# A change to a kernel

A Trainium2 kernel in Tile for eight cores. Each change is traced through the code before it is run; then its result is given, and at the end why.

## The inputs

From the reference program:

~~~python
D_MODEL = 1024
BATCH = 1
SEQ = 256
DEPTH = 2
GRID_W = 64
CTX_LEN = 256
D_CONV = D_MODEL // 4
CONV_K = 3
D_GMLP = D_MODEL // 4
GMLP_GROUPS = 4
GMLP_CHUNK = 128
HEAD_DIM = 64
N_HEADS = D_MODEL // 128
N_KV_HEADS = N_HEADS // 4
Q_PER_KV = N_HEADS // N_KV_HEADS
WINDOW = 128
ATT_BLOCK = 128
ROPE_BASE = 10000.0
N_BRANCH = 3
D_FF_DENSE = ((8 * D_MODEL // 3) + 255) // 256 * 256
N_EXPERTS = 8
TOP_K = 2
D_FF_EXPERT = 7 * D_MODEL // 2
N_DENSE = (DEPTH + 1) // 2
N_MOE = DEPTH // 2
EPS = 1e-6
NEG_INF = -1e30
OFF_CONV = 0
OFF_GMLP = OFF_CONV + 3 * D_CONV
OFF_Q = OFF_GMLP + 2 * D_GMLP
OFF_K = OFF_Q + N_HEADS * HEAD_DIM
OFF_V = OFF_K + N_KV_HEADS * HEAD_DIM
OFF_GATE = OFF_V + N_KV_HEADS * HEAD_DIM
D_IN = OFF_GATE + N_BRANCH * D_MODEL
KV_W = N_KV_HEADS * HEAD_DIM
kernel_name = "hybrid_parallel_conv_gmlp_swa_moe_dit"
_drawn_inputs = setup_float32
def setup_float32(seed: int = 0) -> dict:
    key = jax.random.key(0)
    ks = jax.random.split(key, 24)
    f32 = jnp.float32
    def nrm(k, shape, scale):
        return jax.random.normal(k, shape, f32) * scale
    D = D_MODEL
    return {
        "x": nrm(ks[0], (BATCH, SEQ, D), 1.0),
        "c": nrm(ks[1], (BATCH, D), 1.0),
        "ctx": nrm(ks[2], (BATCH, CTX_LEN, D), 1.0),
        "c_ctx": nrm(ks[3], (D,), 1.0),
        "w_mod": nrm(ks[4], (DEPTH, D, 6 * D), 0.5 * D ** -0.5),
        "b_mod": nrm(ks[5], (DEPTH, 6 * D), 0.01),
        "norm1_g": 1.0 + nrm(ks[6], (DEPTH, D), 0.05),
        "norm2_g": 1.0 + nrm(ks[7], (DEPTH, D), 0.05),
        "w_in": nrm(ks[8], (DEPTH, D, D_IN), D ** -0.5),
        "conv_w": nrm(ks[9], (DEPTH, CONV_K, D_CONV), CONV_K ** -0.5),
        "gmlp_ws": nrm(ks[10], (DEPTH, GMLP_GROUPS, GMLP_CHUNK, GMLP_CHUNK), GMLP_CHUNK ** -0.5),
        "gmlp_b": 1.0 + nrm(ks[11], (DEPTH, GMLP_GROUPS, GMLP_CHUNK), 0.05),
        "attn_sink": nrm(ks[12], (DEPTH, N_HEADS), 0.5),
        "w_br_conv": nrm(ks[13], (DEPTH, D_CONV, D), D_CONV ** -0.5),
        "w_br_gmlp": nrm(ks[14], (DEPTH, D_GMLP, D), D_GMLP ** -0.5),
        "w_br_attn": nrm(ks[15], (DEPTH, N_HEADS * HEAD_DIM, D), (N_HEADS * HEAD_DIM) ** -0.5),
        "w_out": nrm(ks[16], (DEPTH, D, D), D ** -0.5),
        "ffn_w_gu": nrm(ks[17], (N_DENSE, D, 2 * D_FF_DENSE), D ** -0.5),
        "ffn_w_d": nrm(ks[18], (N_DENSE, D_FF_DENSE, D), D_FF_DENSE ** -0.5),
        "moe_router": nrm(ks[19], (N_MOE, D, N_EXPERTS), D ** -0.5),
        "moe_w_gu": nrm(ks[20], (N_MOE, N_EXPERTS, D, 2 * D_FF_EXPERT), D ** -0.5),
        "moe_w_d": nrm(ks[21], (N_MOE, N_EXPERTS, D_FF_EXPERT, D), D_FF_EXPERT ** -0.5),
        "final_norm_g": 1.0 + nrm(ks[22], (D,), 0.05),
    }
def setup_float32(seed=0):
    import zlib
    import numpy as np
    out = dict(_drawn_inputs(seed))
    spreads = {}
    factors = {'ctx': 11.53, 'gmlp_b': 4.459, 'attn_sink': 50.546}
    for name, (base, spread) in spreads.items():
        noise = np.random.default_rng([zlib.crc32(name.encode()), seed]).standard_normal(out[name].shape)
        drawn = base * np.exp(spread * noise) if base else spread * noise
        out[name] = __import__('jax').numpy.asarray(drawn.astype(out[name].dtype))
    for name, factor in factors.items():
        out[name] = (out[name] * factor).astype(out[name].dtype)
    return out
def setup_inputs():
    return {k: jnp.asarray(v).astype(jnp.bfloat16) for k, v in setup_float32(0).items()}
~~~

## The kernel

This version passes the check below. Parts that the changes do not touch are left out, as marked.

~~~python
from contextlib import ExitStack
import numpy as np
from concourse import mybir
import concourse.bass as bass
from concourse.masks import make_identity
ALL = ("core_a", "core_b", "hbm")
BF = mybir.dt.bfloat16
F32 = mybir.dt.float32
U32 = mybir.dt.uint32
I32 = mybir.dt.int32
ALU = mybir.AluOpType
ACT = mybir.ActivationFunctionType
AX = mybir.AxisListType
G = [list(range(8))]
EPS = 1e-6
NE = 4
NEG = -1e30
def input_shard_spec():
    return {
        "w_mod": (None, None, ALL),
        "b_mod": (None, ALL),
        "norm2_g": (None, ALL),
# ... lines 23 to 47 left out
def kernel(tc, ins, outs):
    nc = tc.nc
    with ExitStack() as es:
        _body(nc, tc, ins, outs, es)
def _body(nc, tc, ins, outs, es):
    P = es.enter_context(tc.tile_pool(name="const", bufs=1))
    PS = es.enter_context(tc.psum_pool(name="ps", bufs=1))
    def ptile(shape, dt, name):
        return P.tile(shape, dt, name=name)
    ex = ExitStack()
    E_ = ex.enter_context(tc.tile_pool(name="early", bufs=1))
    W = ex.enter_context(tc.tile_pool(name="work", bufs=2))
    def etile(shape, dt, name):
        return E_.tile(shape, dt, name=name)
    def mm():
        return PS.tile([128, 512], F32, name="mm", tag="mm", bufs=5)
    def tp():
        return PS.tile([128, 1024], BF, name="tp", tag="tp", bufs=2)
    def sm():
        return PS.tile([128, 512], F32, name="sm", tag="sm", bufs=1)
    V, S, T = nc.vector, nc.scalar, nc.tensor
# ... lines 69 to 75 left out
    wmod = [E_.tile([128, 8, 768], BF, name="wmod0", tag="big", bufs=2), None]
# ... lines 77 to 106 left out
    def kc(l, off, w):
        return win[l, :, bass.ds(off, w)].rearrange("(k p) c -> p k c", p=128)
    LW = [{}, {}]
    def pieces(out, l, off, w, step):
        for k in range(0, 8, step):
            nc.sync.dma_start(out=out[:, k:k + step], in_=win[l, k * 128:(k + step) * 128, bass.ds(off, w)].rearrange("(k p) c -> p k c", p=128))
    def load_first(l, step):
# ... lines 114 to 116 left out
        else:
            lb = P.tile([128, 3, 8, 128], BF, name="lb", tag="acts1")
# ... lines 119 to 137 left out
    def load_second(l):
        d = LW[l]
        ga = (etile([128, 8, 384], BF, f"wga{l}") if l == 0 else P.tile([128, 8, 384], BF, name="wga1", tag="acts0"))[:]
        for j in range(3):
            pieces(ga[:, :, j * 128:j * 128 + 128], l, pid * 128 + (2048 + 1024 * j), 128, 2)
        br = etile([128, 8, 128], BF, f"wbrn{l}")
        nc.sync.dma_start(out=br[:, 0:2, :], in_=ins["w_br_conv"][l].rearrange("(k p) c -> p k c", p=128))
# ... lines 145 to 148 left out
        for k in range(0, 8, 2):
            nc.sync.dma_start(out=wo[:, k:k + 2, :], in_=ins["w_out"][l, k * 128:(k + 2) * 128].rearrange("(k p) c -> p k c", p=128))
        d.update(ga=ga, br=br, wo=wo)
    def prep_first(l):
        d = LW[l]
        sv = d["qk"].rearrange("p k (b two i) -> p (k b) two i", two=2, i=16)
        dv = d["rt"].rearrange("p k (b two i) -> p (k b) two i", two=2, i=16)
        V.tensor_copy(dv[:, :, 0, :], sv[:, :, 1, :])
        V.tensor_copy(dv[:, :, 1, :], sv[:, :, 0, :])
        skn = ptile([128, 1], F32, f"skn{l}")
        V.tensor_scalar_mul(skn[:], d["sk"][:], -1.0)
        skp = ptile([128, 1], F32, f"skp{l}")
        V.tensor_copy(skp[:], d["sk"][:])
        cwf = ptile([32, 3], F32, f"cwf{l}")
        V.tensor_copy(cwf[:], d["cw"][:])
        pt = tp()
        T.transpose(pt[:, 0:128], d["gw"][:], ident[:])
        gwt = ptile([128, 128], BF, f"gwt{l}")
        V.tensor_copy(gwt[:], pt[:, 0:128])
        cwd = ptile([32, 3, 32], BF, f"cwd{l}")
        for j in range(3):
            V.tensor_scalar_mul(cwd[:, j, :], ident[0:32, 0:32], cwf[:, j:j + 1])
        d.update(skn=skn, skp=skp, cwd=cwd, gwt=gwt)
    def prep_second(l):
        br = LW[l]["br"]
        wb = (etile if l == 0 else ptile)([128, 8, 128], BF, f"wbr{l}")
        for half in range(2):
            pm = mm()
            for j in range(4):
                a = half * 4 + j
                o = pm[:, j * 128:(j + 1) * 128]
                if a < 4:
                    for c2 in range(2):
                        T.matmul(o[64 * c2:64 * c2 + 64, :], lhsT=i32[:, a % 2, :], rhs=br[:, (a // 2) * 2 + c2, :], start=True, stop=True)
                else:
                    for c4 in range(4):
                        T.matmul(o[32 * c4:32 * c4 + 32, :], lhsT=i64[:, a - 4, :], rhs=br[:, 4 + c4, :], start=True, stop=True, skip_group_check=True)
            S.copy(wb[:, half * 4:half * 4 + 4, :], pm[:].rearrange("p (a c) -> p a c", a=4))
        LW[l]["wb"] = wb
    load_first(0, 8)
    xo = []
    for s in range(2):
        t = etile([128, 2, 128], BF, f"xo{s}")
        nc.sync.dma_start(out=t[:], in_=xsrc[s][:, bass.ds(pid * 128, 128)].rearrange("(t p) d -> p t d", p=128))
        xo.append(t)
    load_second(0)
    bufs = {}
# ... lines 196 to 199 left out
        bufs[n] = phys[b]
    for n in ("m0", "m1", "gst0", "gst1"):
        bufs[n] = phys[n] = ptile([128, 8, 24 if n == "gst0" else 12], F32, n)
    for n in ("st10", "st11", "st20", "st21", "st3", "st4"):
        bufs[n] = phys[n] = ptile([128, 8, 2], F32, n)
    cc = es.enter_context(tc.collective(replica_groups=G, shared_outs=[b[:] for b in phys.values()], sems=len(bufs)))
    sems = dict(zip(bufs, cc.sems))
    def xch(name, src, **kw):
        inc = cc.remote_dma_broadcast_einops(bufs[name][:], src, remote_sem=sems[name], **kw)
        cc.wait_inc(sems[name], inc, acquire=[bufs[name][:]])
        return bufs[name]
    AG = dict(repeat="R p f -> S p R f")
    A2A = dict(rearrange="R p S f -> S p R f")
    def rsqrt(v, n, name, mid=()):
        y = ptile([128, n], F32, f"rstd{name}")
        nc.gpsimd.tensor_tensor(out=y[:], in0=v, in1=nhalf[:, 0:n], op=ALU.pow)
        for f in mid:
            f()
        return y
# ... lines 219 to 234 left out
    ET = mybir.EngineType
    order = es.enter_context(ExitStack())
    order.enter_context(tc.manual_schedule(engines={ET.PE, ET.Activation, ET.DVE, ET.Pool}))
    sil = W.tile([16, 128], F32, name="sil")
# ... lines 239 to 247 left out
    M = [None, None]
    own = [None, None]
    SH = [None, None]
    def ada(l):
        pm = sm()
        for j in range(6):
            for k in range(8):
                T.matmul(pm[:, j * 2:j * 2 + 2], lhsT=wmod[l][:, k, j * 128:(j + 1) * 128], rhs=cTv[:, k, :], start=(k == 0), stop=(k == 7))
        mo = ptile([128, 6, 2], F32, f"mown{l}")
        b = cols[:, 16 + 6 * l:22 + 6 * l]
        for w in range(2):
            V.tensor_add(mo[:, :, w], pm[:, 0:12].rearrange("p (j w) -> p j w", w=2)[:, :, w], b)
        buf = xch(f"m{l}", mo[:].rearrange("p j w -> p (j w)"), **AG)
        M[l] = buf[:].rearrange("p r (j w) -> p (r j) w", w=2)
    def ada_tail(l):
        o = ptile([128, 6, 2], F32, f"own{l}")
        src = M[l].rearrange("p (a d) w -> p a d w", d=8)[:, :, bass.ds(pid, 1), :]
        nc.sync.dma_start(out=o[:].rearrange("p a (o w) -> p a o w", o=1), in_=src)
        own[l] = o
        shb = ptile([128, 2, 8, 2], BF, f"shb{l}")
        for i in range(2):
            V.tensor_copy(shb[:, i], M[l][:, i * 24:i * 24 + 8, :])
        SH[l] = shb
# ... lines 271 to 273 left out
    ssq = W.tile([128, 4], F32, name="ssq")
    junk = E_.tile([128, 2, 1024], BF, name="junk")
# ... lines 276 to 278 left out
    vv = W.tile([128, 4], F32, name="vv")
# ... lines 280 to 287 left out
    def turn(s, hk):
        pt = mm()
        ptv = pt[:].bitcast(BF).rearrange("p (k n) -> p k n", k=4)
        for k in range(4):
            for t in range(2):
                kk = hk * 4 + k
                T.transpose(ptv[:, k, t * 128:(t + 1) * 128], xin[s][:, t, kk * 128:(kk + 1) * 128], ident[:])
        return ptv
    def settle(s, hk, ptv):
        for k in range(4):
            kk = hk * 4 + k
            if hk:
                S.activation(h[s][:, kk, :], ptv[:, k, :], ACT.Identity, scale=a1[:, s, kk:kk + 1], bias=M[0][:, kk, s:s + 1])
            else:
                V.tensor_scalar(h[s][:, kk, :], ptv[:, k, :], a1[:, s, kk:kk + 1], M[0][:, kk, s:s + 1], ALU.mult, ALU.add)
# ... lines 303 to 310 left out
    def proj(ps, wt, hh, n=256, c0=0, c1=128, bias=None):
        for k in range(8):
            T.matmul(ps, lhsT=wt[:, k, c0:c1], rhs=hh[:, k, 0:n], start=(k == 0), stop=(k == 7 and bias is None))
        if bias is not None:
            T.matmul(ps, lhsT=bias[0][:, bias[2] + c0:bias[2] + c1], rhs=bias[1][:], start=False, stop=True)
    kT, vS = {}, {}
    gstat = {}
# ... lines 318 to 333 left out
    def first_shift(s, ps, full, srow, brow):
        pq, pv, pc = ps
        for j in range(2 if s == 0 else 1):
            T.matmul(pq[:, j * 256:(j + 1) * 256], lhsT=brow[:, j * 128:(j + 1) * 128], rhs=srow, start=False, stop=True, skip_group_check=True)
        nv = 96 if full else 64
        for t in range(2):
            T.matmul(pv[:, t * 128:t * 128 + nv], lhsT=srow[:, t * 128:(t + 1) * 128], rhs=brow[:, 256:256 + nv], start=False, stop=True, skip_group_check=True)
        if full:
            T.matmul(pc[:, 0:256], lhsT=brow[:, 352:480], rhs=srow, start=False, stop=True, skip_group_check=True)
    kT, vS, qT, yS, uS, vgS, gstat, gA = {}, {}, {}, {}, {}, {}, {}, {}
    def take_qk(l, s, pq, rb=None):
        nm = f"{l}{s}"
        q = W.tile([64, 256], BF, name="q", tag="q")
        k_ = ptile([64, 256], BF, f"kT{nm}")
        if s == 0:
            tb = tab
            if rb is not None:
                tb = W.tile([128, 2, 256], F32, name="tabr")
                V.tensor_mul(tb[:], tab[:], rb.unsqueeze(1).to_broadcast([128, 2, 256]))
            t1 = W.tile([128, 2, 256], F32, name="t1")
            V.tensor_mul(t1[:], pq[:].rearrange("p (j n) -> p j n", j=2), tb[:])
            V.tensor_add(q[:], t1[0:64, 0, :], t1[0:64, 1, :])
            V.tensor_add(k_[:], t1[64:128, 0, :], t1[64:128, 1, :])
        elif rb is not None:
            V.tensor_mul(k_[:], pq[64:128, 0:256], rb[64:128, :])
        else:
            V.tensor_copy(q[:], pq[0:64, 0:256])
            S.copy(k_[:], pq[64:128, 0:256])
        qT[nm], kT[nm] = q, k_
    def take_v(l, s, pv, full, rs=None):
        nm = f"{l}{s}"
        v = ptile([128, 2, 64], BF, f"v{nm}")
        vg = W.tile([128, 2, 32], F32, name="vg", tag="vg") if l == 0 else ptile([128, 2, 32], F32, "vg1")
        pvv = pv[:].rearrange("p (t c) -> p t c", c=128)
        if rs is None:
            if full:
                S.activation(vg[:], pvv[:, 0:2, 64:96], ACT.Gelu_apprx_tanh)
            V.tensor_copy(v[:], pvv[:, 0:2, 0:64])
        else:
            for t in range(2):
                if full:
                    S.activation(vg[:, t, :], pvv[:, t, 64:96], ACT.Gelu_apprx_tanh, scale=rs[:, t:t + 1])
        vS[nm], vgS[nm] = v, vg
        if full:
            for t in range(2):
                V.bn_stats(gstat[l][:, s * 12 + t * 6:s * 12 + t * 6 + 6], vg[:, t, :])
        if rs is not None:
            for t in range(2):
                S.activation(v[:, t, :], pvv[:, t, 0:64], ACT.Copy, scale=rs[:, t:t + 1])
    CV = {}
    def take_cu(l, s, pc, rb=None, rb2=None):
        nm = f"{l}{s}"
        u = W.tile([64, 256], BF, name="u", tag="u") if rb is None else None
        hs = W.tile([32, 256], F32, name="hs")
        bg = W.tile([32, 256], F32, name="bg")
        ch = W.tile([32, 258], BF, name="ch")
# ... lines 390 to 401 left out
    def take_u(l, s, pc, rb):
        u = W.tile([64, 256], BF, name="u", tag="u")
        ut = W.tile([64, 256], F32, name="ut")
        V.tensor_mul(ut[32:64, :], pc[96:128, 0:256], rb[96:128, :])
        S.activation(u[32:64, :], ut[32:64, :], ACT.Gelu_apprx_tanh)
        uS[f"{l}{s}"] = u
    def branches(l, s):
        nm = f"{l}{s}"
        if nm not in yS:
            yS[nm] = (etile if l == 0 else ptile)([128, 256], BF, f"ys{nm}")
        return yS[nm]
    def conv(l, s):
        nm = f"{l}{s}"
        ch, bg = CV[nm]
        y = branches(l, s)
        pcv = mm()
        for j in range(3):
            T.matmul(pcv[0:32, 0:256], lhsT=LW[l]["cwd"][:, j, :], rhs=ch[:, j:j + 256], start=(j == 0), stop=(j == 2))
        V.tensor_mul(y[0:32, :], bg[:], pcv[0:32, 0:256])
    def gates_mm(l, s, hh, stop=True, parts=((0, 2), (2, 3))):
        pgs = []
        for j0, j1 in parts:
            pg = mm()
            for j in range(j0, j1):
                for k in range(8):
                    T.matmul(pg[:, (j - j0) * 256:(j - j0 + 1) * 256], lhsT=LW[l]["ga"][:, k, j * 128:(j + 1) * 128], rhs=hh[:, k, :], start=(k == 0 and (stop or j == j0)), stop=(stop and k == 7), skip_group_check=not stop)
            pgs.append(pg)
        return pgs
    def warm(n):
        pw = mm()
        for _ in range(n):
            T.matmul(pw[:, 0:256], lhsT=ident[:], rhs=iota[:], start=True, stop=True)
    def gates_shift(pgs, srow, brow):
        for j in range(3):
            T.matmul(pgs[j // 2][:, (j % 2) * 256:(j % 2 + 1) * 256], lhsT=brow[:, j * 128:j * 128 + 128], rhs=srow, start=False, stop=True, skip_group_check=True)
    def gates_act(l, s, pgs, rb=None):
        ga = (etile if l == 0 else ptile)([128, 3, 256], BF, f"ga{l}{s}")
        for (j0, j1), pg in zip(((0, 2), (2, 3)), pgs):
            n = j1 - j0
            src = pg[:, 0:n * 256].rearrange("p (j n) -> p j n", j=n)
            if rb is not None:
                gt = W.tile([128, 2, 256], F32, name="gt")
                V.tensor_mul(gt[:, 0:n, :], src, rb.unsqueeze(1).to_broadcast([128, n, 256]))
                src = gt[:, 0:n, :]
            S.activation(ga[:, j0:j1, :], src, ACT.Tanh, scale=0.5)
        gA[f"{l}{s}"] = ga
    GL = {}
    def gmlp_stats(l, n, mid=()):
        stv = bufs[f"gst{l}"][:].rearrange("p r (t c) -> p t r c", c=6)
        mv = W.tile([128, n, 2], F32, name="mv")
        for t in range(n):
            V.bn_aggr(mv[:, t, :], stv[:, t])
        ve = W.tile([128, n], F32, name="ve")
        V.tensor_scalar_add(ve[:], mv[:, :, 1], EPS)
        GL[l] = mv, rsqrt(ve[:], n, f"G{l}", mid)
    def gmlp_vn(l, s):
        mv, rs = GL[l]
        vn = W.tile([128, 2, 32], BF, name="vn")
        for t in range(2):
            c = s * 2 + t
            V.tensor_scalar(vn[:, t, :], vgS[f"{l}{s}"][:, t, :], mv[:, c, 0:1], rs[:, c:c + 1], ALU.subtract, ALU.mult)
        pg = sm()
        for t in range(2):
            T.matmul(pg[32:64, t * 128:(t + 1) * 128], lhsT=vn[:, t, :], rhs=LW[l]["gwt"][:], start=True, stop=True)
        return pg
    def gmlp_out(l, s, pg):
        nm = f"{l}{s}"
        sp = W.tile([64, 256], F32, name="sp")
        V.tensor_add(sp[32:64, :].rearrange("p (t n) -> p t n", t=2), pg[32:64, 0:256].rearrange("p (t n) -> p t n", t=2), LW[l]["gb"][32:64, :].unsqueeze(1).to_broadcast([32, 2, 128]))
        V.tensor_mul(yS[nm][32:64, :], sp[32:64, :], uS[nm][32:64, :])
    def scores(l, s, n):
        ps = mm()
        qs = qT[f"{l}{s}"][:, n * 128:(n + 1) * 128]
        if s == 0:
            mc = 128 if n == 0 else 0
            T.matmul(ps[:, 0:256], lhsT=qs, rhs=kT[f"{l}0"][:], start=True, stop=False, skip_group_check=True)
            T.matmul(ps[:, mc:mc + 128], lhsT=ident[:], rhs=msk[:, n, :], start=False, stop=True, skip_group_check=True)
            T.matmul(ps[:, 256:512], lhsT=qs, rhs=kT[f"{l}1"][:], start=True, stop=True, skip_group_check=True)
        else:
            T.matmul(ps[:, 0:256], lhsT=qs, rhs=kT[f"{l}1"][:], start=True, stop=True)
        return ps
    def smax_m(l, s, ps):
        w = 512 if s == 0 else 256
        mx = W.tile([128, 1], F32, name="mx", bufs=2)
        V.reduce_max(mx[:], ps[:, 0:w], axis=AX.X)
        nm_ = W.tile([128, 1], F32, name="nm", bufs=2)
        V.tensor_scalar(nm_[:], mx[:], -0.125, LW[l]["skn"][:, 0:1], ALU.mult, ALU.min)
        return ps, nm_, w
    def smax_e(l, x):
        ps, nm_, w = x
        p = W.tile([128, 512], BF, name="p", bufs=2)
        sm_ = W.tile([128, 1], F32, name="sme", bufs=2)
        es_ = W.tile([128, 1], F32, name="es", bufs=2)
        S.activation(es_[:], LW[l]["skp"][:], ACT.Exp, bias=nm_[:, 0:1])
        S.activation(p[:, 0:w], ps[:, 0:w], ACT.Exp, scale=0.125, bias=nm_[:, 0:1], accum_out=sm_[:])
        return p, sm_, es_, w
    def smax_a(l, s, ps):
        return smax_e(l, smax_m(l, s, ps))
    def smax_b(x):
        p, sm_, es_, w = x
        V.tensor_add(sm_[:], sm_[:], es_[:])
        iv = W.tile([128, 1], F32, name="iv", bufs=2)
        V.reciprocal(iv[:], sm_[:])
        pb = W.tile([128, 512], BF, name="pb", bufs=2)
        V.tensor_scalar_mul(pb[:, 0:w], p[:, 0:w], iv[:, 0:1])
        pt = tp()
        for j in range(w // 128):
            T.transpose(pt[:, j * 128:(j + 1) * 128], pb[:, j * 128:(j + 1) * 128], ident[:])
        return pt, w
    def av_a(x):
        pt, w = x
        pT = W.tile([128, 512], BF, name="pT", bufs=2)
        V.tensor_copy(pT[:, 0:w], pt[:, 0:w])
        return pT, w
    def av_b(l, s, n, x):
        pT, w = x
        nk = w // 128
        po = mm()
        vs = ([vS[f"{l}0"][:, 0, :], vS[f"{l}0"][:, 1, :]] if s == 0 else []) + [vS[f"{l}1"][:, 0, :], vS[f"{l}1"][:, 1, :]]
        for j in range(nk):
            T.matmul(po[64:128, 0:128], lhsT=vs[j], rhs=pT[:, j * 128:(j + 1) * 128], start=(j == 0), stop=(j == nk - 1))
        S.copy(branches(l, s)[64:128, n * 128:(n + 1) * 128], po[64:128, 0:128])
    def send_y(l, s):
        return xch(f"y{l}{s}", yS[f"{l}{s}"][:], repeat="R (a b) f -> S (R b) a f", sizes={"a": 8})
    def mixed(l, s):
        nm = f"{l}{s}"
        ya, ga = bufs["y" + nm], gA[nm]
        mix = P.tile([128, 256], BF, name="mx" + nm, tag=f"mx{s}")
        t = []
        for j, (a0, a1_) in enumerate(((0, 2), (2, 4), (4, 8))):
            pb = mm()
            for a in range(a0, a1_):
                T.matmul(pb[:, 0:256], lhsT=LW[l]["wb"][:, a, :], rhs=ya[:, a, :], start=(a == a0), stop=(a == a1_ - 1))
            m_ = W.tile([128, 256], F32, name=f"mg{j}")
            V.scalar_tensor_tensor(m_[:], ga[:, j, :], 1.0, pb[:, 0:256], ALU.add, ALU.mult)
            t.append(m_)
        V.tensor_add(t[0][:], t[0][:], t[1][:])
        V.tensor_add(mix[:], t[0][:], t[2][:])
        return xch(f"mix{nm}", mix[:], **AG)
    def wout(l, s):
        ma = bufs[f"mix{l}{s}"]
        po = mm()
        for k in range(8):
            T.matmul(po[:, 0:256], lhsT=LW[l]["wo"][:, k, :], rhs=ma[:, k, :], start=(k == 0), stop=(k == 7))
        return po
    def send_norm(x, a, tag, s):
        xt = P.tile([128, 256], BF, name=f"xs{tag}{s}", tag=f"xs{s or 0}", bufs=2)
        V.tensor_scalar_mul(xt[:], x[:], a)
        xch(f"xt{tag}{s}", xt[:], **AG)
        sq = W.tile([128, 256], BF, name="sq")
        S.activation(sq[:], x[:], ACT.Square)
        ps = sm()
        for t in range(2):
            T.matmul(ps[:, t:t + 1], lhsT=sq[:, t * 128:(t + 1) * 128], rhs=ones[:], start=True, stop=True)
        so = ptile([128, 2], F32, f"so{tag}{s}")
        V.tensor_copy(so[:], ps[:, 0:2])
        xch(f"st{tag}{s}", so[:], **AG)
    def recv_rstd(tag, s, mid=()):
        st = bufs[f"st{tag}{s}"]
        v = W.tile([128, 2], F32, name="v2")
        V.tensor_reduce(v[:], st[:].rearrange("p r t -> p t r"), axis=AX.X, op=ALU.add)
        V.tensor_scalar(v[:], v[:], 1.0 / 1024, EPS, ALU.mult, ALU.add)
        return rsqrt(v[:], 2, f"N{tag}{s}", mid), v
    def norm_a(tag, s, mid=()):
        rs, v = recv_rstd(tag, s, mid)
        sv = W.tile([128, 2, 2], BF, name="sv", bufs=2)
        V.memset(sv[:], 0.0)
        V.tensor_mul(sv[:, :, s], v[:], rs[:])
        dgs = []
        for t in range(2):
            dg = W.tile([128, 128], F32, name="dg", bufs=4)
            V.tensor_scalar_mul(dg[:], identf[:], rs[:, t:t + 1])
            dgs.append(dg)
        return rs, sv, dgs
    def norm_b(x, own_bufs=None):
        rs, sv, dgs = x
        pr = tp()
        for t in range(2):
            T.transpose(pr[0:2, t * 128:(t + 1) * 128], sv[:, t, :], ident[:])
        if own_bufs is None:
            srow, rb = W.tile([2, 256], BF, name="srow", bufs=2)[:], W.tile([128, 256], F32, name="rb", bufs=2)[:]
        else:
            rb, srow = own_bufs
        S.copy(srow, pr[0:2, 0:256])
        pb = sm()
        for t in range(2):
            T.matmul(pb[:, t * 128:(t + 1) * 128], lhsT=onesf[:], rhs=dgs[t][:], start=True, stop=True)
        S.copy(rb, pb[:, 0:256])
        return rs, rb, srow
    def brows(l, i, parts, name):
        w = sum(c for _, c in parts)
        out = (etile if l == 0 else ptile)([2, w], BF, name)
        o = 0
        for wt, c in parts:
            for c0 in range(0, c, 384):
                n = min(384, c - c0)
                pm = mm()
                for k in range(8):
                    T.matmul(pm[0:2, 0:n], lhsT=SH[l][:, i, k, :], rhs=wt[:, k, c0:c0 + n], start=(k == 0), stop=(k == 7))
                S.copy(out[:, o:o + n], pm[0:2, 0:n])
                o += n
        return out
    def gain(l, par, s, grow, name):
        a = ptile([128, 1], F32, name)
        V.scalar_tensor_tensor(a[:], own[l][:, par, s:s + 1], 1.0, cols[:, grow:grow + 1], ALU.add, ALU.mult)
        return a
    def halfgate(l, par, s, name, f=0.5):
        a = ptile([128, 1], F32, name)
        V.tensor_scalar_mul(a[:], own[l][:, par, s:s + 1], f)
        return a
    wgu = E_.tile([128, 8, 704], BF, name="wgu", tag="big", bufs=2)
    gsrc = ins["ffn_w_gu"][0]
    for j in range(2):
        for k in range(8):
            nc.sync.dma_start(out=wgu[:, k, j * 352:(j + 1) * 352], in_=gsrc[k * 128:(k + 1) * 128, bass.ds(pid * 352 + 2816 * j, 352)])
    wfd = etile([128, 3, 1024], BF, "wfd")
    dsrc = ins["ffn_w_d"][0]
    for k in range(3):
        n = 128 if k < 2 else 96
        for j in range(2):
            nc.sync.dma_start(out=wfd[0:n, k, j * 512:(j + 1) * 512], in_=dsrc[k * 128:k * 128 + n, j * 512:(j + 1) * 512])
    wmod[1] = E_.tile([128, 8, 768], BF, name="wmod1", tag="big", bufs=2)
    for k in range(8):
        for j in range(2):
            nc.sync.dma_start(out=wmod[1][:, k, j * 384:(j + 1) * 384], in_=ins["w_mod"][1, k * 128:(k + 1) * 128, j * 384:(j + 1) * 384])
    load_first(1, 4)
    load_second(1)
    rtr = ptile([128, 8, 8], BF, "rtr")
    nc.sync.dma_start(out=rtr[:], in_=ins["moe_router"][0].rearrange("(k p) e -> p k e", p=128))
    x1, x2 = [None, None], [None, None]
    gstat[0] = ptile([128, 24], F32, "gs0")
    f1 = first(0, 1, h[1], True)
    take_qk(0, 1, f1[0])
    take_v(0, 1, f1[1], True)
    f0 = first(0, 0, h[0], True)
    take_v(0, 0, f0[1], True)
    xch("gst0", gstat[0][:], **AG)
    take_cu(0, 1, f1[2])
    take_cu(0, 0, f0[2])
    take_qk(0, 0, f0[0])
    sc = [scores(0, 1, n) for n in range(2)]
    pg1 = gates_mm(0, 1, h[1])
    sa = [smax_a(0, 1, p) for p in sc]
    gmlp_stats(0, 4)
    conv(0, 1)
    conv(0, 0)
    sc0 = [scores(0, 0, n) for n in range(2)]
    sb = [smax_b(x) for x in sa]
    pg = gmlp_vn(0, 1)
    at = [av_a(x) for x in sb]
    for n in range(2):
        av_b(0, 1, n, at[n])
    gmlp_out(0, 1, pg)
    send_y(0, 1)
    sm0 = [smax_m(0, 0, sc0[n]) for n in range(2)]
    sa = [smax_e(0, x) for x in sm0]
    gates_act(0, 1, pg1)
    pg0 = gates_mm(0, 0, h[0], True, ((0, 2),))
    prep_second(0)
    mixed(0, 1)
    sb = [smax_b(x) for x in sa]
    pg = gmlp_vn(0, 0)
    at = [av_a(x) for x in sb]
    for n in range(2):
        av_b(0, 0, n, at[n])
    gmlp_out(0, 0, pg)
    send_y(0, 0)
    pg0 += gates_mm(0, 0, h[0], True, ((2, 3),))
    gates_act(0, 0, pg0)
    pt = tp()
    T.transpose(pt[:, 0:128], rows2[:], ident[:])
    V.tensor_copy(cols[:, 36:40], pt[:, 0:4])
    for s in (1, 0):
        pt = tp()
        for t in range(2):
            T.transpose(pt[:, t * 128:(t + 1) * 128], xo[s][:, t, :], ident[:])
        S.copy(x0T[s][:], pt[:, 0:256])
    FC = ((0, 128), (128, 256), (256, 352))
    def ffn_mm(s, i, stop=False):
        xt = bufs[f"xt1{s}"]
        f0, f1 = FC[i]
        pg = mm()
        for j in range(2):
            for k in range(8):
                T.matmul(pg[0:f1 - f0, j * 256:(j + 1) * 256], lhsT=wgu[:, k, 352 * j + f0:352 * j + f1], rhs=xt[:, k, :], start=(k == 0 and j == 0), stop=False, skip_group_check=True)
        return pg
    def ffn_act(s, i, pg, nrm, act):
        f0, f1 = FC[i]
        n = f1 - f0
        for j in range(2):
            T.matmul(pg[0:n, j * 256:(j + 1) * 256], lhsT=bf0[j][:, f0:f1], rhs=nrm[2], start=False, stop=True, skip_group_check=True)
        gu = W.tile([128, 2, 256], F32, name="gu")
        V.tensor_mul(gu[0:n], pg[0:n, :].rearrange("p (j n) -> p j n", j=2), nrm[1][0:n, :].unsqueeze(1).to_broadcast([n, 2, 256]))
        sg = W.tile([128, 256], F32, name="sg")
        S.activation(sg[0:n, :], gu[0:n, 0, :], ACT.Silu)
        V.tensor_mul(act[0:n, i, :], sg[0:n, :], gu[0:n, 1, :])
    def ffn_down(s, act):
        part = E_.tile([128, 8, 256], BF, name="part", bufs=2)
        for dd in range(4):
            pd = mm()
            for j in range(2):
                d = dd * 2 + j
                for i, (f0, f1) in enumerate(FC):
                    n = f1 - f0
                    T.matmul(pd[:, j * 256:(j + 1) * 256], lhsT=wfd[0:n, i, d * 128:(d + 1) * 128], rhs=act[0:n, i, :], start=(i == 0), stop=(i == 2))
            if dd % 2:
                V.tensor_copy(part[:, dd * 2:dd * 2 + 2, :], pd[:].rearrange("p (j n) -> p j n", j=2))
            else:
                S.copy(part[:, dd * 2:dd * 2 + 2, :], pd[:].rearrange("p (j n) -> p j n", j=2))
        xch(f"red{s}", part[:], **A2A)
    def res2(s):
        rd = bufs[f"red{s}"]
        pr = mm()
        for k in range(8):
            T.matmul(pr[:, 0:256], lhsT=ident[:], rhs=rd[:, k, :], start=(k == 0), stop=(k == 7))
        x2[s] = P.tile([128, 256], F32, name=f"x2{s}", tag="xr", bufs=4)
        V.scalar_tensor_tensor(x2[s][:], pr[:, 0:256], own[0][:, 5, s:s + 1], x1[s][:], ALU.mult, ALU.add)
        send_norm(x2[s], g2[s][:, 0:1], 2, s)
    def res1(s):
        po = wout(0, s)
        x1[s] = P.tile([128, 256], F32, name=f"x1{s}", tag="xr", bufs=4)
        V.scalar_tensor_tensor(x1[s][:], po[:, 0:256], hg[s][:, 0:1], x0T[s][:], ALU.mult, ALU.add)
        send_norm(x1[s], g1[s][:, 0:1], 1, s)
    hg = [halfgate(0, 2, s, f"hg0{s}") for s in range(2)]
    g1 = [gain(0, 4, s, 37, f"ga20{s}") for s in range(2)]
    res1(1)
    mixed(0, 0)
    bf0 = [brows(0, 1, [(wgu[:, :, j * 352:(j + 1) * 352], 352)], f"bf0{j}") for j in range(2)]
    res1(0)
    act1, act0 = W.tile([128, 3, 256], BF, name="act"), W.tile([128, 3, 256], BF, name="act")
    warm(12)
    p0 = ffn_mm(1, 0)
    na1 = norm_a(1, 1)
    na0 = norm_a(1, 0)
    p1 = ffn_mm(1, 1)
    n1 = norm_b(na1)
    ffn_act(1, 0, p0, n1, act1)
    ada(1)
    p2 = ffn_mm(1, 2)
    ffn_act(1, 1, p1, n1, act1)
    q0 = ffn_mm(0, 0)
    ffn_act(1, 2, p2, n1, act1)
    n0 = norm_b(na0)
    q1 = ffn_mm(0, 1)
    ffn_act(0, 0, q0, n0, act0)
    q2 = ffn_mm(0, 2)
    ffn_act(0, 1, q1, n0, act0)
    ffn_act(0, 2, q2, n0, act0)
    ffn_down(1, act1)
    ada_tail(1)
    g2 = [gain(1, 1, s, 36, f"ga11{s}") for s in range(2)]
    ffn_down(0, act0)
    prep_first(1)
    d1 = LW[1]
    res2(1)
    b1 = brows(1, 0, [(d1["qk"], 128), (d1["rt"], 128), (d1["vv"][:], 96), (d1["cu"], 128)], "b1")
    res2(0)
    prep_second(1)
    shx = E_.tile([128, 8, 128], BF, name="shx", bufs=1)
    V.tensor_copy(shx[:], SH[1][:, 1, :, 0:1].to_broadcast([128, 8, 128]))
    plb = sm()
    for k in range(8):
        T.matmul(plb[:, 0:8], lhsT=shx[:, k, :], rhs=rtr[:, k, :], start=(k == 0), stop=(k == 7))
    lgb = ptile([128, 8], F32, "lgb")
    S.copy(lgb[:], plb[:, 0:8])
    hot = ptile([128, 1], F32, "hot")
    S.activation(hot[:], ones[:], ACT.Gelu_apprx_tanh)
    hx = bufs["xt20"]
    gstat[1] = ptile([128, 12], F32, "gs1")
    keep = [(phys["bcB"][:, i:i + 2, :].rearrange("p a n -> p (a n)").bitcast(F32), phys["bcB"][0:2, i + 2, :]) for i in (0, 3)]
    nac = norm_a(2, 1)
    na = norm_a(2, 0)
    f0 = first(1, 0, hx, True, True)
    nx1 = norm_b(na, keep[0])
    first_shift(0, f0, True, nx1[2], b1)
    take_v(1, 0, f0[1], True, nx1[0])
    xch("gst1", gstat[1][:], **AG)
    nc1 = norm_b(nac, keep[1])
    b1g = brows(1, 0, [(d1["ga"], 384)], "b1g")
    ex.close()
    WB = es.enter_context(tc.tile_pool(name="wexpB", bufs=1, reuse_waits="tile"))
    wl = ExitStack()
    W = wl.enter_context(tc.tile_pool(name="workL", bufs=1, reuse_waits="tile"))
    quart = pid % 4
    WT = {}
    def load_gu(i, lo, hi, step):
        n = (hi - lo) * 128
        w_ = WB.tile([128, 8, 2, n], BF, name="we", tag=f"we{n}", bufs={256: 7, 384: 3}[n])
        src = ins["moe_w_gu"][0, i]
        for k in range(0, 8, step):
            for j in range(2):
                nc.sync.dma_start(out=w_[:, k:k + step, j, :], in_=src[k * 128:(k + step) * 128, bass.ds(quart * 896 + (j * 3584 + lo * 128), n)].rearrange("(k p) c -> p k c", p=128))
        for f in range(lo, hi):
            WT["g", i, f] = w_, (f - lo) * 128
    def load_d(i, step):
        w_ = WB.tile([128, 7, 1024], BF, name="wd", tag="wd", bufs=2)
        src = ins["moe_w_d"][0, i]
        for k in range(0, 7, step):
            n = min(step, 7 - k)
            if step == 1:
                for j in range(2):
                    nc.sync.dma_start(out=w_[:, k, j * 512:(j + 1) * 512], in_=src[k * 128:(k + 1) * 128, j * 512:(j + 1) * 512])
            else:
                nc.sync.dma_start(out=w_[:, k:k + n, :], in_=src[k * 128:(k + n) * 128, :].rearrange("(k p) c -> p k c", p=128))
        WT["d", i] = w_
    PARTS = ((0, 2), (2, 4), (4, 7))
    for i in range(2):
        for a, b in PARTS:
            load_gu(i, a, b, 2 if i == 0 and b - a == 2 else 1)
        if i == 0:
            load_d(i, 1)
    hg1 = halfgate(1, 2, 0, "hg1")
    g3 = gain(1, 4, 0, 38, "ga21")
    rb2 = W.tile([128, 256], F32, name="rb2")
    f1 = first(1, 1, bufs["xt21"], False, True)
    first_shift(1, f1, False, nc1[2], b1)
    take_u(1, 0, f0[2], nx1[1])
    take_qk(1, 0, f0[0], nx1[1])
    take_qk(1, 1, f1[0], nc1[1])
    pg0 = gates_mm(1, 0, hx, False, ((0, 2),))
    S.activation(rb2[:], nx1[1], ACT.Square)
    S.activation(hot[:], ones[:], ACT.Exp)
    sc0 = [scores(1, 0, n) for n in range(2)]
    take_v(1, 1, f1[1], False, nc1[0])
    sm0 = []
    gmlp_stats(1, 2, [lambda n=n: sm0.append(smax_m(1, 0, sc0[n])) for n in range(2)])
    sa = [smax_e(1, x) for x in sm0]
    pg = gmlp_vn(1, 0)
    sb = [smax_b(sa[0])]
    pg0 += gates_mm(1, 0, hx, False, ((2, 3),))
    sb.append(smax_b(sa[1]))
    at = [av_a(sb[0])]
    av_b(1, 0, 0, at[0])
    take_cu(1, 0, f0[2], nx1[1], rb2)
    at.append(av_a(sb[1]))
    conv(1, 0)
    av_b(1, 0, 1, at[1])
    gmlp_out(1, 0, pg)
    gates_shift(pg0, nx1[2], b1g)
    warm(8)
    send_y(1, 0)
    gates_act(1, 0, pg0, nx1[1])
    mixed(1, 0)
    warm(12)
    po = wout(1, 0)
    x3 = P.tile([128, 256], F32, name="x3", tag="xr", bufs=4)
    V.scalar_tensor_tensor(x3[:], po[:, 0:256], hg1[:, 0:1], x2[0][:], ALU.mult, ALU.add)
    def send3(x, a, tag):
        send_norm(x, a, tag, "")
    send3(x3, g3[:, 0:1], 3)
    after = ptile([1, 2], F32, "after")
    nc.sync.dma_start(out=after[:], in_=x3[0:1, 0:2])
    load_d(1, 1)
    for i in range(2, NE):
        for a, b in PARTS[0:3 if i < 3 else 1]:
            load_gu(i, a, b, 4)
    banks = [mm() for _ in range(5)]
    for i, b in enumerate(banks):
        if i % 2:
            S.mul(b[:].rearrange("p (j n) -> p j n", j=2), iota[:].unsqueeze(1).to_broadcast([128, 2, 256]), 0.0)
        else:
            V.memset(b[:], 0.0)
    order.close()
    wl.close()
    W = es.enter_context(tc.tile_pool(name="workM", bufs=1, reuse_waits="tile"))
    def ltile(shape, dt, name, tag=None):
        return W.tile(shape, dt, name=name, tag=tag or name)
    xt3 = bufs["xt3"]
    lg = W.tile([128, 2, 8], F32, name="lg")
    pl = sm()
    for t in range(2):
        for k in range(8):
            T.matmul(pl[:, t * 8:(t + 1) * 8], lhsT=xt3[:, k, t * 128:(t + 1) * 128], rhs=rtr[:, k, :], start=(k == 0), stop=(k == 7))
    htok = ltile([128, 2, 1024], BF, "htok", "hB")
    pts = []
    for t in range(2):
        pt = tp()
        for k in range(8):
            T.transpose(pt[:, k * 128:(k + 1) * 128], xt3[:, k, t * 128:(t + 1) * 128], ident[:])
        pts.append(pt)
    rs3 = recv_rstd(3, "")[0]
    for t in range(2):
        V.scalar_tensor_tensor(lg[:, t, :], pl[:, t * 8:(t + 1) * 8], rs3[:, t:t + 1], lgb[:], ALU.mult, ALU.add)
        S.activation(htok[:, t, :], pts[t][:], ACT.Copy, scale=rs3[:, t:t + 1])
    top = W.tile([128, 2, 8], F32, name="top")
    ix = W.tile([128, 2, 8], U32, name="ix")
    for t in range(2):
        V.max(out=top[:, t, :], in_=lg[:, t, :])
        V.max_index(out=ix[:, t, :], in_max=top[:, t, :], in_values=lg[:, t, :])
    eq = W.tile([128, 2, 2, NE], F32, name="eq")
    V.tensor_tensor(out=eq[:], in0=ix[:, :, 0:2].rearrange("p t c -> p c t").unsqueeze(3).to_broadcast([128, 2, 2, NE]), in1=me[:].unsqueeze(1).unsqueeze(1).to_broadcast([128, 2, 2, NE]), op=ALU.is_equal)
    maskb = W.tile([128, 2, NE], BF, name="maskb")
    V.tensor_add(maskb[:], eq[:, 0], eq[:, 1])
    pp = sm()
    n1, n2, n3 = NE, 2 * NE, 3 * NE
    T.matmul(pp[:, n2:n3], lhsT=onesb[:], rhs=maskb[:, 0, :], start=True, stop=False, skip_group_check=True)
    T.matmul(pp[:, n2:n3], lhsT=onesb[:], rhs=maskb[:, 1, :], start=False, stop=True, skip_group_check=True)
    T.matmul(pp[:, 0:n1], lhsT=tri[:], rhs=maskb[:, 0, :], start=True, stop=True, skip_group_check=True)
    T.matmul(pp[:, n1:n2], lhsT=tri[:], rhs=maskb[:, 1, :], start=True, stop=False, skip_group_check=True)
    T.matmul(pp[:, n1:n2], lhsT=onesb[:], rhs=maskb[:, 0, :], start=False, stop=True, skip_group_check=True)
    off = W.tile([128, 2, NE], F32, name="off")
    V.tensor_scalar(off[:], maskb[:], -512.0, 512.0, ALU.mult, ALU.add)
    cnt = W.tile([1, 2 * NE], I32, name="cnt")
    V.tensor_scalar_max(cnt[:, 0:NE], pp[0:1, n2:n3], 1.0)
    pos = W.tile([128, 2, NE], F32, name="pos")
    V.tensor_add(pos[:], off[:], pp[:, 0:n2].rearrange("p (t i) -> p t i", t=2))
    sr = [T.shape_register(4 + i) for i in range(2 * NE)]
    def counts(lo):
        _, nv_ = nc.values_load_multi_w_load_instructions(cnt[0:1, lo:lo + NE], engines=(mybir.EngineType.PE,), min_val=1, max_val=256, skip_runtime_bounds_check_because="a sum of 256 zeros and ones, at least 1")
        T.move_shape(sr[lo:lo + NE], [[(1, n)] for n in nv_])
    counts(0)
    def dmm(out, lhsT, rhs, r, **kw):
        return T.matmul(out.shape_from_register(sr[r]), lhsT=lhsT, rhs=rhs.shape_from_register(sr[r]), **kw)
    se = [None] * NE
    def select(i, eng):
        se[i] = ltile([128, 2, 256], BF, f"se{i}", f"se{i % 2}")
        for t in range(2):
            eng.tensor_scalar(se[i][:, t, :], iota[:], pos[:, t, i:i + 1], None, ALU.is_equal)
    df = W.tile([128, 2], F32, name="df")
    th = W.tile([128, 2], F32, name="th")
    gate = W.tile([128, 2, NE], F32, name="gate")
    def gates():
        V.tensor_sub(df[:], top[:, :, 0], top[:, :, 1])
        S.activation(th[:], df[:], ACT.Tanh, scale=0.5)
        V.tensor_sub(gate[:], eq[:, 0], eq[:, 1])
        for t in range(2):
            V.scalar_tensor_tensor(gate[:, t, :], gate[:, t, :], th[:, t:t + 1], maskb[:, t, :], ALU.mult, ALU.add)
        V.tensor_scalar_mul(gate[:], gate[:], 0.5)
        c2 = W.tile([1, NE], F32, name="c2")
        V.tensor_scalar(c2[:], pp[0:1, n2:n3], 128.5, 255.0, ALU.is_ge, ALU.mult)
        V.tensor_scalar_add(cnt[:, NE:2 * NE], c2[:], 1.0)
    nb = [0]
    def bank():
        nb[0] += 1
        return banks[nb[0] % 5]
    def ev(o, i, n):
        if n % 2:
            S.copy(o, i)
        else:
            V.tensor_copy(o, i)
    hold = [None, None, phys["bcA"], phys["bcB"]]
    def gather(i):
        h_ = hold[i] if i > 1 else ltile([128, 8, 256], BF, f"hg{i}", f"hg{i}")
        for kk in range(4):
            ph = bank()
            for k in range(2):
                for t in range(2):
                    d = (kk * 2 + k) * 128
                    dmm(ph[:, k * 256:(k + 1) * 256], htok[:, t, d:d + 128], se[i][:, t, :], i, start=(t == 0), stop=(t == 1))
            if kk % 2:
                for k in range(2):
                    S.activation(h_[:, kk * 2 + k, :], ph[:, k * 256:(k + 1) * 256], ACT.Identity, bias=M[1][:, 24 + kk * 2 + k, 0:1])
            else:
                V.tensor_add(h_[:, kk * 2:kk * 2 + 2, :], ph[:].rearrange("p (k n) -> p k n", k=2), M[1][:, 24 + kk * 2:26 + kk * 2, 0:1].to_broadcast([128, 2, 256]))
        return h_
    def gated(i):
        g_ = W.tile([128, 2, 256], BF, name="selg")
        for t in range(2):
            V.tensor_scalar(g_[:, t, :], iota[:], pos[:, t, i:i + 1], gate[:, t, i:i + 1], ALU.is_equal, ALU.mult)
        pt = tp()
        for st in range(2):
            for t in range(2):
                T.transpose(pt[:, st * 256 + t * 128:st * 256 + (t + 1) * 128], g_[:, t, st * 128:(st + 1) * 128], ident[:])
        x = ltile([128, 2, 256], BF, f"gT{i}")
        V.tensor_copy(x[:], pt[:, 0:512].rearrange("p (s n) -> p s n", s=2))
        return x
    pair = [None, None]
    def up(i, fs):
        if pair[i // 2] is None:
            pair[i // 2] = P.tile([128, 2, 7, 256], BF, name=f"ac{i}", tag=f"acts{i // 2}")
        a_ = pair[i // 2][:, i % 2]
        for f in fs:
            w_, c = WT["g", i, f]
            pg = bank()
            for j in range(2):
                for k in range(8):
                    dmm(pg[:, j * 256:(j + 1) * 256], w_[:, k, j, c:c + 128], hg[i][:, k, :], i, start=(k == 0), stop=(k == 7))
            sg = W.tile([128, 256], BF, name="sgm", bufs=2)
            S.activation(sg[:], pg[:, 0:256], ACT.Silu)
            V.tensor_mul(a_[:, f, :], sg[:], pg[:, 256:512])
    def down(i):
        a_ = pair[i // 2][:, i % 2]
        yT = phys["bxB"] if i == 3 else ltile([128, 8, 256], BF, f"yT{i}", ("hA", "hB", "hB")[i])
        for dd in range(4):
            pd = bank()
            for j in range(2):
                d = (dd * 2 + j) * 128
                for f in range(7):
                    dmm(pd[:, j * 256:(j + 1) * 256], WT["d", i][:, f, d:d + 128], a_[:, f, :], i, start=(f == 0), stop=(f == 6))
            ev(yT[:, dd * 2:dd * 2 + 2, :], pd[:].rearrange("p (k n) -> p k n", k=2), dd)
        return yT
    def turned(i, yT):
        y_ = hold[i][:].rearrange("p k n -> p (k n)").rearrange("p (s d) -> p s d", s=2) if i > 1 else ltile([128, 2, 1024], BF, f"ye{i}", f"hg{i}")[:]
        for st in range(2):
            pt = tp()
            for k in range(8):
                T.transpose(pt[:, k * 128:(k + 1) * 128], yT[:, k, st * 128:(st + 1) * 128], ident[:])
            ev(y_[:, st, :], pt[:], st)
        return y_
    def scatter(ii, out, add=None):
        for dd in range(4):
            pd = bank()
            for j in range(2):
                d = (dd * 2 + j) * 128
                o_ = pd[:, j * 256:(j + 1) * 256]
                for i in ii:
                    T.matmul(o_, lhsT=ye[i][:, 0, d:d + 128], rhs=gT[i][:, 0, :], start=(i == ii[0]), stop=False, skip_group_check=True)
                for i in ii:
                    dmm(o_, ye[i][:, 1, d:d + 128], gT[i][:, 1, :], NE + i, start=False, stop=(i == ii[-1]), skip_group_check=True)
            src = pd[:].rearrange("p (j n) -> p j n", j=2)
            o = out[:, dd * 2:dd * 2 + 2, :]
            if add is None:
                ev(o, src, dd)
            else:
                V.tensor_add(o, src, add[:, dd * 2:dd * 2 + 2, :])
    hg = [None] * NE
    gT, yTs, ye = [None] * NE, [None] * NE, [None] * NE
    select(0, V)
    select(1, V)
    gates()
    hg[0] = gather(0)
    up(0, range(2))
    load_gu(3, *PARTS[1], 4)
    select(2, V)
# ... lines 1026 to 1052 left out
    for dd in range(4):
        pd = bank()
        for j in range(2):
            d = (dd * 2 + j) * 128
            o_ = pd[:, j * 256:(j + 1) * 256]
            T.matmul(o_, lhsT=ye[2][:, 0, d:d + 128], rhs=gT[2][:, 0, :], start=True, stop=False, skip_group_check=True)
            dmm(o_, ye[2][:, 1, d:d + 128], gT[2][:, 1, :], NE + 2, start=False, stop=True, skip_group_check=True)
        V.tensor_add(early2[:, dd * 2:dd * 2 + 2, :], pd[:].rearrange("p (j n) -> p j n", j=2), early[:, dd * 2:dd * 2 + 2, :])
    ye[3] = turned(3, yTs[3])
# ... lines 1062 to 1067 left out
    x4 = P.tile([128, 256], F32, name="x4", tag="xr", bufs=4)
# ... lines 1069 to 1082 left out
~~~

## The check

Each version is built for the chip and then run in the instruction-level simulator with its race detector on. The run must end, and the outputs must be finite and agree with the reference within bounds. A version can fail by a data race, a semaphore race, a deadlock, NaN or inf, wrong values, a read of memory that it has not written, or a refusal by the build. The simulator fills memory that was never written with NaN and refuses most reads of bytes that still belong to an earlier tile. Tile gives a tile its slot at its first write; tiles of one tag take their slots in the order in which the code first writes them, while other ready work may be reordered; a deadlock over slots is found when the kernel is built.

## Change 1, to the kernel above

~~~diff
--- before.py
+++ after.py
@@ -657,17 +657,20 @@
     sa = [smax_e(0, x) for x in sm0]
     gates_act(0, 1, pg1)
     pg0 = gates_mm(0, 0, h[0], True, ((0, 2),))
-    prep_second(0)
-    mixed(0, 1)
     sb = [smax_b(x) for x in sa]
     pg = gmlp_vn(0, 0)
     at = [av_a(x) for x in sb]
+    prep_second(0)
     for n in range(2):
         av_b(0, 0, n, at[n])
     gmlp_out(0, 0, pg)
     send_y(0, 0)
     pg0 += gates_mm(0, 0, h[0], True, ((2, 3),))
+    mixed(0, 1)
     gates_act(0, 0, pg0)
+    bf0 = [brows(0, 1, [(wgu[:, :, j * 352:(j + 1) * 352], 352)], f"bf0{j}") for j in range(1)]
+    mixed(0, 0)
+    bf0.append(brows(0, 1, [(wgu[:, :, 352:704], 352)], "bf01"))
     pt = tp()
     T.transpose(pt[:, 0:128], rows2[:], ident[:])
     V.tensor_copy(cols[:, 36:40], pt[:, 0:4])
@@ -725,8 +728,6 @@
     hg = [halfgate(0, 2, s, f"hg0{s}") for s in range(2)]
     g1 = [gain(0, 4, s, 37, f"ga20{s}") for s in range(2)]
     res1(1)
-    mixed(0, 0)
-    bf0 = [brows(0, 1, [(wgu[:, :, j * 352:(j + 1) * 352], 352)], f"bf0{j}") for j in range(2)]
     res1(0)
     act1, act0 = W.tile([128, 3, 256], BF, name="act"), W.tile([128, 3, 256], BF, name="act")
     warm(12)
@@ -754,8 +755,8 @@
     prep_first(1)
     d1 = LW[1]
     res2(1)
+    res2(0)
     b1 = brows(1, 0, [(d1["qk"], 128), (d1["rt"], 128), (d1["vv"][:], 96), (d1["cu"], 128)], "b1")
-    res2(0)
     prep_second(1)
     shx = E_.tile([128, 8, 128], BF, name="shx", bufs=1)
     V.tensor_copy(shx[:], SH[1][:, 1, :, 0:1].to_broadcast([128, 8, 128]))
@@ -777,7 +778,6 @@
     take_v(1, 0, f0[1], True, nx1[0])
     xch("gst1", gstat[1][:], **AG)
     nc1 = norm_b(nac, keep[1])
-    b1g = brows(1, 0, [(d1["ga"], 384)], "b1g")
     ex.close()
     WB = es.enter_context(tc.tile_pool(name="wexpB", bufs=1, reuse_waits="tile"))
     wl = ExitStack()
@@ -818,10 +818,11 @@
     take_u(1, 0, f0[2], nx1[1])
     take_qk(1, 0, f0[0], nx1[1])
     take_qk(1, 1, f1[0], nc1[1])
-    pg0 = gates_mm(1, 0, hx, False, ((0, 2),))
     S.activation(rb2[:], nx1[1], ACT.Square)
     S.activation(hot[:], ones[:], ACT.Exp)
     sc0 = [scores(1, 0, n) for n in range(2)]
+    pg0 = gates_mm(1, 0, hx, False, ((0, 2),))
+    b1g = brows(1, 0, [(d1["ga"], 384)], "b1g")
     take_v(1, 1, f1[1], False, nc1[0])
     sm0 = []
     gmlp_stats(1, 2, [lambda n=n: sm0.append(smax_m(1, 0, sc0[n])) for n in range(2)])
~~~

### Trace

1. Hunks in order.
 - Hunk 1a: `prep_second(0)` moves after `av_a`, and `mixed(0, 1)` moves after the second `pg0` part. Touches `mm` banks, `wb0`, `y01`, `mix01`.
 - Hunk 1b: `bf0` and `mixed(0, 0)` move ahead of the `cols` transpose. Touches `wgu`, `SH[0]`, `y00`, `mix00`, `mm`.
 - Hunk 2: the old `mixed(0, 0)` and `bf0` lines between the two `res1` calls go.
 - Hunk 3: `res2(0)` moves ahead of `b1`. Touches `mm`, `sm`, `xr`.
 - Hunk 4: `b1g` leaves its place before `ex.close()`.
 - Hunk 5: `gates_mm(1, 0, ..., ((0, 2),))` moves after `scores`, and `b1g` follows it, before `take_v(1, 1)`. Touches `mm` (5 slots).

2. Hunk 1a, `mm` count. `pg0[0]` stays live until `gates_act(0, 0)`. `prep_second` takes two tiles, freed by `S.copy(wb...)`. `av_b` takes two, freed by its own `S.copy`. Then `pg0[1]` gives 2 live, and `mixed` adds 3, making 5. Is a sixth needed before `gates_act`? No: `pb` for j = 0, 1, 2 is the last need, and each is freed by `V.scalar_tensor_tensor`. `wb` is written before `mixed` reads `LW[l]["wb"]`.

3. Hunk 1b. Who writes `SH[0]`? The call of `ada_tail(0)` is not printed, but the old `bf0` needed it, and no such call stands among the printed lines between the new and old places, so it comes earlier. `wgu` gets its DMAs before this point. `gates_act(0, 0)` precedes `brows` on ACT, freeing both `pg0` banks. `mixed(0, 0)` reads `gA["00"]`, set by that call, and `y00`, sent by `send_y(0, 0)` above.

4. Shared receive buffers. The map from names to `phys` is left out. For each s the order y, mix, xt, red, xt2 is unchanged, and only the interleaving between s = 0 and s = 1 moves. Nothing printed shows an overwrite; the map itself stays unseen.

5. Hunks 2 and 3. `hg` and `g1` still precede `res1`. `res2(0)` reads `red0`, sent by `ffn_down(0, act0)` above. Its `sm` tile waits for the `so` copy of `res2(1)`, earlier on DVE. `b1` is still complete before `first_shift`.

6. Hunk 4, pool lifetime: does `b1g` touch memory closed by `ex.close()`? With l = 1 its output is a `ptile`; `d1["ga"]` is `P` tag `acts0`, and `SH[1]` is a `ptile`. `acts0` is next written in `up(0, ...)`. Lifetime is sound.

7. Hunk 5, `mm` slots. `first` is left out, but `first_shift` unpacks `pq, pv, pc`. Could `pv` be in `sm` or `tp`? `norm_b(na, keep[0])` takes both between `first(1, 0)` and `take_v(1, 0)`; with `sm` at one buffer, the passing order would already block on `pb`. `mm` tiles are the likely reading: f0 has three, and f1 (not full) has two.
 - After `take_v(1, 0)`: f0 pq and pc live, 2.
 - After `first(1, 1)`: plus f1 pq and pv, 4.
 - After both `take_qk`: f0 pc, f1 pv, 2.
 - `scores` twice: 4.
 - `gates_mm` part (0, 2): 5.
 - `brows` for `b1g`, width 384, one chunk `pm = mm()`: a sixth.
 The old order reached exactly 5 here, since `b1g` had come and gone before `first(1, 1)`.

8. Can any of the five be freed before `pm`? The schedule is held by `tc.manual_schedule` on PE, Activation, DVE and Pool.
 - f1 pv is freed by `S.activation(v[:, t, :], pvv[:, t, 0:64], ...)` in `take_v(1, 1)`, on ACT after `S.copy(out[:, o:o + n], pm...)`.
 - Both score banks are freed by `smax_e`'s `S.activation(p...)`, also later on ACT.
 - f0 pc is handed to `take_cu(1, 0, f0[2], ...)`, later still; that body is partly left out.
 - `pg0[0]` waits for `gates_shift` on PE and then `gates_act`.
 ACT's in-order `S.copy` waits for the `pm` matmuls, and those wait for a bank that only instructions behind that copy, or behind those matmuls on PE, release. The Trainium skill's PSUM page gives 8 banks per partition; 5 + 2 + 1 tiles already use all of them, so no spare bank exists.

9. Weighing. Hunks 1 to 4 close on the printed lines, apart from the unseen `phys` map. Hunk 5 makes a slot cycle on `mm`, independent of timing, and it is found at build. The residual doubt is how `first` places `pv` and `pc`. Forecast: a deadlock over the `mm` slots at `b1g`.

Verdict before the run: it deadlocks (chance of passing: 6 in 100).

### Result

The version deadlocked.

~~~text
concourse.bass_interp.DeadlockException: Deadlock detected!
Tile mm_1753 (needed by I-1754, InstMatmult from kernel.py::600) is waiting for a slot of tag 'mm' (without tag= or offset=, a tile's tag is its name) of pool 'ps' (bufs=5); all of that tag's slots are held by mm_1495, mm_1682, mm_1727, mm_1731, mm_1735.
Tile we_2151 (needed by I-2152, InstDMACopy from kernel.py::793) is waiting for a slot of tag 'we256' of pool 'wexpB' (bufs=7); all of that tag's slots are held by we_1575, we_1584, we_1625, we_1642, we_1956, we_1961, we_1971.
Tile wd_2422 (needed by I-2423, InstDMACopy from kernel.py::805) is waiting for a slot of tag 'wd' (without tag= or offset=, a tile's tag is its name) of pool 'wexpB' (bufs=2); all of that tag's slots are held by wd_1610, wd_1941.
If the tiles on a line above must be live at the same time, raise bufs= for their tag or give some of them another tag.
Core 0, ins I-1755, InstMatmult from kernel.py::600 deadlocked waiting for instruction I-1754, InstMatmult from kernel.py::600 to start in instruction I-1755
Core 0, ins I-1756, InstMatmult from kernel.py::600 deadlocked waiting for instruction I-1755, InstMatmult from kernel.py::600 to start in instruction I-1756
Core 0, ins I-1762, InstTensorCopy from kernel.py::601 deadlocked waiting for instruction I-1761, InstMatmult from kernel.py::600 to complete in instruction I-1762
Core 0, ins I-1765, InstActivation from kernel.py::382 deadlocked waiting for instruction I-1762, InstTensorCopy from kernel.py::601 to start in instruction I-1765
Core 0, ins I-1766, InstActivation from kernel.py::382 deadlocked waiting for instruction I-1765, InstActivation fro
~~~

## Trying a fix

Steps 7 and 8 found it: `mm_1753`, the `pm` of `b1g`, lacks a slot. The holders fit f0 `pc` (`mm_1495`), f1 `pv` (`mm_1682`), the scores (`mm_1727`, `mm_1731`) and `pg0[0]` (`mm_1735`). The repair can run `b1g` before `pg0[0]` takes the fifth slot.

~~~diff
--- before.py
+++ after.py
@@ -822,6 +822,6 @@
     S.activation(hot[:], ones[:], ACT.Exp)
     sc0 = [scores(1, 0, n) for n in range(2)]
+    b1g = brows(1, 0, [(d1["ga"], 384)], "b1g")
     pg0 = gates_mm(1, 0, hx, False, ((0, 2),))
-    b1g = brows(1, 0, [(d1["ga"], 384)], "b1g")
     take_v(1, 1, f1[1], False, nc1[0])
     sm0 = []
~~~

After both `scores` four `mm` tiles live, so `pm` takes the fifth. Its `S.copy` waits for nothing behind it and frees the slot for `pg0[0]`; `take_v(1, 1)` and `smax_e` then drain as in the passing order. The `we256` and `wd` waits should be downstream. The remaining risk is a fault hidden in the earlier hunks, chiefly the `phys` map, which is left out; likely each stream keeps its own buffers, so passing is favoured. Chance of passing: 87 in 100.

The patched version passed the check.

The run confirms that all the moves of change 1 pass together once `b1g` precedes `pg0[0]`; no hunk was tested alone, and the patched version was not run on a chip. The patch cures the fault for the check. It gives up one part of the change: the `gates_mm` part `(0, 2)` no longer comes directly after `scores`. The tiles that `first` takes and the mapping in `phys` were inferred, because those lines are left out; the try marks this with "fit" and "likely".

## Why change 1 failed

When all slots of a tag are held, a new tile can take one only after an earlier tile of the tag is released, and under `manual_schedule` PE and Activation keep the written order. A request must therefore not depend on a release that is written behind it on an engine it holds up. The rule comes from the five buffers of `mm` and that fixed order. Before the change `b1g` stood ahead of `first(1, 1)`, so its bank was released before the count rose to five.

On a chip. The build stops while the instructions are being ordered, so no program exists and nothing reaches a chip.

The trace in hindsight. The forecast was right. Steps 7 and 8 decided it: the count to a sixth `mm` tile, then the ACT and PE order that keeps all five held. Step 7 inferred the banks of `first`, whose body is left out; the five holders fit that reading. Step 4 left the `phys` map open, and the patched version keeps those moves, which settles that doubt under the check. Step 3 rested on an unprinted `ada_tail(0)`, and those lines are likewise kept by the patched version.

To carry over. When a call that takes a tile is moved under a manual schedule, count the live tiles of its tag at the new place. If they fill the tag, check that at least one is released by instructions that do not stand behind the request, or behind anything that waits for it, on their engine.
